# A change to a kernel

A Trainium2 kernel in raw Bass. Each change is traced through the code before it is run; then its result is given, and at the end why.

## The inputs

From the reference program:

~~~python
D_MODEL = 1024
BATCH = 1
SEQ = 256
DEPTH = 2
GRID_W = 64
CTX_LEN = 256
N_MIXERS = 4
ALPHA = (2 * DEPTH) ** 0.25
BETA = (8 * DEPTH) ** -0.25
LN_EPS = 1e-5
SHORT_CONV = 3
MOD_CHUNKS = 6
HY_ORDER = 2
HY_BANDS = 8
HY_EMB = 1 + 2 * HY_BANDS
HY_FILTER_W = 64
HY_TARGET = 1e-2
HY_FAST = 0.3
HY_SLOW = 1.5
RW_HEAD = 64
RW_HEADS = D_MODEL // RW_HEAD
RW_DECAY_LORA = 64
RW_AAA_LORA = 64
RW_GATE_LORA = 160
RW_GN_EPS = 64e-5
SSD_INNER = 2 * D_MODEL
SSD_HEAD = 64
SSD_HEADS = SSD_INNER // SSD_HEAD
SSD_STATE = 128
SSD_GROUPS = 4
SSD_CHUNK = 64
GDN_HEAD = 128
GDN_QK_HEADS = D_MODEL // GDN_HEAD
GDN_V_HEADS = 2 * GDN_QK_HEADS
GDN_CHUNK = 64
FFN_DENSE = 2816
N_EXPERTS = 8
TOP_K = 2
FFN_EXPERT = 3584
F32 = jnp.float32
kernel_name = 'hybrid_hyena_rwkv7_ssd_gdn_moe_trunk'
~~~

The reference program's inputs, by name, type and shape:

~~~text
x: float32 [1, 256, 1024]
c: float32 [1, 1024]
ctx: float32 [1, 256, 1024]
c_ctx: float32 [1024]
mod_w: float32 [2, 1024, 6144]
mod_b: float32 [2, 6144]
ln_g: float32 [2, 2, 1024]
ln_b: float32 [2, 2, 1024]
hy_w_in: float32 [1024, 3072]
hy_b_in: float32 [3072]
hy_conv_w: float32 [3, 3072]
hy_conv_b: float32 [3072]
hy_f_w1: float32 [17, 64]
hy_f_b1: float32 [64]
hy_f_w2: float32 [64, 64]
hy_f_b2: float32 [64]
hy_f_freq: float32 [2, 64]
hy_f_w3: float32 [64, 4096]
hy_decay: float32 [4, 1024]
hy_skip: float32 [2, 1024]
hy_w_out: float32 [1024, 1024]
hy_b_out: float32 [1024]
rw_mu: float32 [6, 1024]
rw_w_rkv: float32 [3, 1024, 1024]
rw_w0: float32 [2, 1024]
rw_w1: float32 [2, 1024, 64]
rw_w2: float32 [2, 64, 1024]
rw_a0: float32 [2, 1024]
rw_a1: float32 [2, 1024, 64]
rw_a2: float32 [2, 64, 1024]
rw_g1: float32 [1024, 160]
rw_g2: float32 [160, 1024]
rw_k_k: float32 [1024]
rw_k_a: float32 [1024]
rw_r_k: float32 [16, 64]
rw_lnx_g: float32 [1024]
rw_lnx_b: float32 [1024]
rw_w_out: float32 [1024, 1024]
ssd_w_in: float32 [1024, 5184]
ssd_conv_w: float32 [3, 3072]
ssd_conv_b: float32 [3072]
ssd_dt_bias: float32 [2, 32]
ssd_A_log: float32 [2, 32]
ssd_d_skip: float32 [32]
ssd_norm_g: float32 [2048]
ssd_w_out: float32 [2048, 1024]
gdn_w_in: float32 [1024, 6208]
gdn_conv_w: float32 [3, 4096]
gdn_dt_bias: float32 [2, 16]
gdn_A_log: float32 [2, 16]
gdn_norm_g: float32 [128]
gdn_w_out: float32 [2048, 1024]
ffn_w13: float32 [1, 1024, 5632]
ffn_w2: float32 [1, 2816, 1024]
moe_router: float32 [1, 1024, 8]
moe_w13: float32 [1, 8, 1024, 7168]
moe_w2: float32 [1, 8, 3584, 1024]
~~~

## The kernel

This version passes the check below. Parts that the changes do not touch are left out, as marked.

~~~python
from contextlib import ExitStack
import math
import numpy as np
import concourse.bass as bass
from concourse import mybir
F32 = mybir.dt.float32
I32 = mybir.dt.int32
U32 = mybir.dt.uint32
ALU = mybir.AluOpType
ACT = mybir.ActivationFunctionType
AXX = mybir.AxisListType.X
P = 128
D = 1024
KT = D // P
SEQ = 256
T = 2 * SEQ
NB = T // P
DEPTH = 2
ALPHA = (2 * DEPTH) ** 0.25
LN_EPS = 1e-5
HY_BANDS = 8
HY_EMB = 1 + 2 * HY_BANDS
HY_W = 64
FFN = 2816
FT = FFN // P
C = 64
HN = 64
RW_GN_EPS = 64e-5
DECAY = math.exp(-0.5)
GATE_LORA = 160
N_EXP = 8
FE = 3584
EJ = FE // 512
QN = 32
LEVELS = (2, 4, 8, 16)
RS = 2048
RN = 6
ERN = 7
ROWS = {}
# ... lines 40 to 54 left out
ROW_FILL = [96, 112, 128, 88]
def constants():
# ... lines 57 to 61 left out
    common = np.concatenate([ident, mean, same_head, same_head / HN, np.ones((P, P)),
                             np.tile(np.arange(N_EXP), (P, 1)), i[:, None] < i[None, :], np.tile(i, (P, 1))], 1)
    L = SEQ
# ... lines 65 to 86 left out
    def level(b, after_rows):
        pair = in_row // (2 * b) == in_col // (2 * b)
        r2, c2 = in_row // b % 2, in_col // b % 2
        return pair & (r2 == 1) & (c2 == 0) if after_rows else pair & (r2 == 0) & (c2 == 1)
    pos = np.arange(T) % C
    reset = [np.tile(pos != 0, (P, 1)), np.tile(pos != C - 1, (P, 1))]
# ... lines 93 to 97 left out
PER = dict(proj=8, k_copied=1, sg=2, rate=2, r_copied=1, v_copied=1, g_copied=1, ksq=1, ksum=1, kstd=1,
# ... lines 99 to 104 left out
DVE_LINKS = 36
GROUPS = dict(gates=("sg", "rate"), exps=("e_incl", "e_inv", "e_excl"), decayed_all=("r_t", "k_t", "b_t", "a_t"),
              chunk_full=("m_full", "n_full", "g_full", "y_local"), chunk_taken=("mo_ready", "nd_ready", "gt_ready"))
IN_GROUP = {name: (group, n, len(names)) for group, names in GROUPS.items() for n, name in enumerate(names)}
def _expert_steps():
    pe, act, dve = [], [], []
    for j in range(EJ):
        pe += [f"gate{j}"] + [f"turned{j - 1}"] * (j > 0) + ["shares_turned"] * (j == 4) + [f"up{j}"]
        pe += [f"y{j - 1}"] * (j > 0)
        act += [f"silu{j}"] + [f"hidden{j - 1}"] * (j > 0) + ["shareT"] * (j == 4)
        dve += ["share"] * (j == 3) + [f"h{j}"] + ["pick"] * (j == 4)
    last = EJ - 1
    pe += [f"turned{last}", f"y{last}", "gathered"] + [f"spread{o}" for o in range(4)]
    act += [f"hidden{last}", "xg"]
    dve += ["yg0", "yg1"] + [f"added{o}" for o in range(4)]
    return dict(expert_products=pe, expert_copies=act, expert_vectors=dve)
STEPS = _expert_steps()
class Chain:
    def __init__(self, eng, sem):
        self.eng, self.sem, self.n, self.base, self.off = eng, sem, 0, 0, 0
    def __call__(self, ins):
        self.n += 1
        ins.then_inc(self.sem, 1)
        self.eng.wait_ge(self.sem, self.off + self.base + self.n)
    def enter(self, i, per):
        self.base, self.n, self.per, self.off = self.base + self.n, 0, per, i * per
    def leave(self, count):
        assert self.n == self.per, (self.n, self.per)
        self.base, self.n, self.off = self.base + count * self.per, 0, 0
class Ring:
    def __init__(self, eng, loaded):
        self.eng, self.loaded, self.n, self.it16, self.free = eng, loaded, 0, 0, {}
    def slot_to_load(self, done):
        slot, self.n = self.n % RN, self.n + 1
        if slot in self.free:
            self.eng.wait_ge(*self.free[slot])
        self.free[slot] = done
        return slot
    def loaded_slot(self):
        n, self.n = self.n, self.n + 1
        self.eng.wait_ge(self.loaded[n % RN], self.it16 + 16 * (n // RN + 1))
        return n % RN
# ... lines 147 to 160 left out
    def read_loop(self, chunks, body):
        rounds, start = chunks // RN, self.n
        with self.eng.Fori(0, rounds) as i:
            self.it16 = i * 16
            for j in range(RN):
                body(i * RN + j)
        self.it16, self.n = 0, start + rounds * RN
        for c in range(rounds * RN, chunks):
            body(c)
def with_loop(eng, n, body):
    rounds, rest = divmod(n, RN)
    with eng.Fori(0, rounds) as i:
        for j in range(RN):
            body(i * RN + j, j)
    for j in range(rest):
        body(rounds * RN + j, j)
def build(nc, a, out, consts, upto=99, dump=None):
    ctx = ExitStack()
    with ctx, nc.allow_non_contiguous_dma(reason="a few short columns"):
        sems = {}
        def sem(name):
            name = IN_GROUP.get(name, (name,))[0]
            if name not in sems:
                sems[name] = ctx.enter_context(nc.semaphore(name))
            return sems[name]
        arena = ctx.enter_context(nc.sbuf_tensor("arena", [P, 53000], F32))
        bank = [ctx.enter_context(nc.psum_tensor(f"bank{i}", [P, 512], F32)) for i in range(8)]
        at = [0]
        def mark(n=None):
            if n is not None:
                at[0] = n
            return at[0]
        def sb(*shape):
            n = int(np.prod(shape))
            v = arena[:, at[0]:at[0] + n]
            at[0] += n
            assert at[0] <= 53000, at[0]
            if len(shape) == 2:
                v = v.rearrange("p (a b) -> p a b", b=shape[1])
            if len(shape) == 3:
                v = v.rearrange("p (a b c) -> p a b c", b=shape[1], c=shape[2])
            return v
        common = sb(7 * P + N_EXP)
        expert_no = common[:, 5 * P:5 * P + N_EXP]
        before, slot_no = common[:, 5 * P + N_EXP:6 * P + N_EXP], common[:, 6 * P + N_EXP:]
        ident, meanm, heads1, heads64, ones = (common[:, P * j:P * (j + 1)] for j in range(5))
# ... lines 207 to 209 left out
        eps = sb(4)
        xt_at = mark()
        XT = sb(KT, T)
        table = mark()
        sb(3400)
        UT = sb(KT, T)
# ... lines 216 to 224 left out
        ZT = sb(NB, D)
        KSP = sb(8, D)
# ... lines 227 to 240 left out
        Y = UT.rearrange("p a b -> p (a b)").rearrange("p (s f d) -> p s f d", s=2, f=4)
# ... lines 242 to 245 left out
        H = Hf.rearrange("p (f t) -> p f t", t=T)
        SQ = sb(KT, T)
# ... lines 248 to 259 left out
        UP = sb(KT, 2, SEQ + 2)
        XX, XM = sb(KT, T), sb(KT, T)
        pair_end = mark()
        XK, XV, XR = sb(KT, T), sb(KT, T), sb(KT, SEQ)
        HW, HA, G1a, G1b = sb(T), sb(T), sb(SEQ), sb(SEQ)
        YT = sb(KT, SEQ)
# ... lines 266 to 272 left out
        Kf, KK, KS, Vf, Vt, Rf, Gf = sb(T), sb(T), sb(T), sb(T), sb(NB, P), sb(SEQ), sb(SEQ)
        At, Bt, Kt = ([sb(T), sb(T)] for _ in range(3))
        Rt = [sb(SEQ), sb(SEQ)]
        DC, KD = [sb(8), sb(8)], sb(SEQ)
        SG, AS = [sb(T), sb(T)], [sb(T), sb(T)]
        CS, EP, EN, EX = sb(T), sb(T), sb(T), sb(T)
# ... lines 279 to 281 left out
        ARR = [sb(NB, P) for _ in range(2)]
        TT = [[sb(NB, P) for _ in range(2)] for _ in range(2)]
        Q = [sb(NB, P) for _ in range(2)]
        WU = [[t[d].rearrange("p (b c) -> p b c", c=P) for t in (At, Kt)] for d in range(2)]
        MO, ND = [sb(8, C) for _ in range(2)], [sb(8, C) for _ in range(2)]
        GT = [sb(SEQ) for _ in range(2)]
        ST = [sb(8, C) for _ in range(2)]
        YF, YS, YN = sb(SEQ), sb(SEQ), sb(SEQ)
        assert mark() <= pair_end, (mark(), pair_end)
        mark(table)
        XTOK = sb(2, D)
# ... lines 293 to 303 left out
        UTOK = sb(2, D)
        HTOK = [sb(512), sb(512)]
# ... lines 306 to 309 left out
        OUT = sb(2, D)
        XG = sb(KT, P)
        HT = [sb(4, P), sb(4, P)]
        YG = sb(D)
# ... lines 314 to 317 left out
        def col(name, j):
            tile, first, n = ROWS[name]
            assert j < n
            return vec[:, tile * P + first + j:tile * P + first + j + 1]
        def mv(layer, chunk, k, s):
            return modv[layer][:, chunk * KT + k, 1 - s:2 - s]
# ... lines 324 to 327 left out
        def dcol(name, i):
            tile, first, n = ROWS[name]
            return vec[:, bass.ds(tile * P + first + i, 1)]
        def each4(m):
            return m.unsqueeze(1).to_broadcast([P, 4, P])
        def b4(b):
            return bank[b][:, :].rearrange("p (b c) -> p b c", b=4)
        def each4q(m):
            return m.unsqueeze(1).to_broadcast([m.shape[0], NB, QN])
        def quarter(q):
            return slice(QN * q, QN * q + QN)
        def packed(b):
            return bank[b][:, 0:P].rearrange("p (b c) -> p b c", b=NB)
        JOINED = (4, 6)
        def c4(b):
            return bank[b][:, 0:4 * C].rearrange("p (b c) -> p b c", b=4)
        def hd(h):
            return slice(HN * h, HN * h + HN)
        def waiter(eng, i):
            def w(name, c):
                if name in IN_GROUP:
                    _, n, size = IN_GROUP[name]
                    eng.wait_ge(sem(name), i * 2 * size + (c - 1) * size + n + 1)
                else:
                    eng.wait_ge(sem(name), i * PER[name] + c)
            return w
        def settle(eng):
            eng.sem_inc(sem("settled"), 1)
        def step(eng, steps, name, item):
            eng.wait_ge(sem(steps), (item + 1) * len(STEPS[steps]) + STEPS[steps].index(name) + 1)
        CHUNKS = [[0, 1, 2, 3, 4, 5, 6, 7], [3, 2, 1, 0, 7, 6, 5, 4]]
# ... lines 359 to 364 left out
            def load(name, dst, src, n=16):
                sp.dma_start(dst, src).then_inc(sem(name), 16)
# ... lines 367 to 387 left out
            def load_mod(layer):
                w = a["mod_w"][layer].rearrange("(k p) n -> p k n", p=P)
                ld.load_loop(24, lambda c: (sem("mod_full"), c + 1 + 24 * layer),
                             lambda c, s: sp.dma_start(ring[s].rearrange("p (k n) -> p k n", n=256),
                                                       w[:, :, bass.ds(c * 256, 256)]).then_inc(w_loaded[s], 16))
            def load_cols(w, n, name, first=0):
                w = w.rearrange("(k p) n -> p k n", p=P)
                for c in range(n):
                    s = ld.slot_to_load((sem(name), first + 2 * c + 2))
                    sp.dma_start(ring[s].rearrange("p (k n) -> p k n", n=256), w[:, :, c * 256:(c + 1) * 256])\
                        .then_inc(w_loaded[s], 16)
# ... lines 399 to 404 left out
                def load13(f, s):
                    dst = ring[s].rearrange("p (h k n) -> p h k n", h=2, n=P)
                    sp.dma_start(dst[:, 0], w13[:, :, 0, bass.ds(f * P, P)]).then_inc(w_loaded[s], 16)
                    sp.dma_start(dst[:, 1], w13[:, :, 1, bass.ds(f * P, P)]).then_inc(up_loaded[s], 16)
# ... lines 409 to 471 left out
        def _(pe):
# ... lines 473 to 526 left out
                def body(c):
                    s = rg.loaded_slot()
                    pe.wait_ge(sem("mod_taken"), c + 1 + 30 * layer)
                    w = ring[s].rearrange("p (k n) -> p k n", n=256)
                    for k in range(KT):
                        last = pe.matmul(bank[s][0:2, 0:256], silu_c[:, k, :], w[:, k, :], start=(k == 0),
                                         stop=(k == KT - 1))
                    last.then_inc(sem("mod_full"), 1)
# ... lines 535 to 540 left out
            def layer_norm(n, width=T):
                cols = slice(T - width, T)
                pe.wait_ge(sem("residual_done"), 8 * n)
                for k in range(KT):
                    last = pe.matmul(bank[0][:, 0:width], meanm, XT[:, k, cols], start=(k == 0), stop=(k == KT - 1))
                last.then_inc(sem("ln_mean"), 1)
                for k in range(KT):
                    pe.wait_ge(sem("ln_square"), 8 * (n - 1) + k + 1)
                    last = pe.matmul(bank[1][:, 0:width], meanm, SQ[:, k, 0:width], start=(k == 0), stop=(k == KT - 1))
                last.then_inc(sem("ln_var"), 1)
            if upto >= 2:
                pe.wait_ge(sem("u_ready"), 1)
                def turn_v(m):
                    pe.wait_ge(sem("conv_done"), m + 1)
                    if m >= 2:
                        pe.wait_ge(sem("v_taken"), m - 1)
                    for t in range(NB):
                        last = pe.transpose(bank[4 + m % 2][:, t * P:(t + 1) * P], cv[m % 2][:, t * P:(t + 1) * P], ident)
                    last.then_inc(sem("v_turned"), 1)
# ... lines 560 to 570 left out
                for n in range(2):
                    X = [X1, X2][n]
# ... lines 573 to 583 left out
                    def forward(g):
                        half, s = g // 2, g % 2
                        if g + 4 * n >= 1:
                            pe.wait_ge(sem("bins_taken"), g + 4 * n)
                        for f in range(4):
                            for tt in range(2):
                                last = pe.matmul(bank[f][:, :], fwd[:, tt, f * P:(f + 1) * P],
                                                 ZT[:, 2 * s + tt, half * 512:half * 512 + 512],
                                                 start=(tt == 0), stop=(tt == 1))
                        last.then_inc(sem("bins_full"), 1)
                    def inverse(g):
                        half, s = g // 2, g % 2
                        pe.wait_ge(sem("product_ready"), 4 * n + g + 1)
                        for ct in range(4):
                            if 16 * n + 4 * g + ct >= 4:
                                pe.wait_ge(sem("long_taken"), 16 * n + 4 * g + ct - 3)
                            for f in range(4):
                                last = pe.matmul(bank[4 + ct][:, 0:SEQ], Y[:, g % 2, f, ct * P:(ct + 1) * P],
                                                 inv[:, f, :], start=(f == 0), stop=(f == 3))
                            last.then_inc(sem("long_full"), 1)
# ... lines 604 to 621 left out
                def hidden(f):
                    s = rg.loaded_slot()
                    b = 2 * (s % 2)
                    pe.wait_ge(up_loaded[s], rg.it16 + 16 * ((rg.n - 1 - ffn_start) // RN + 1))
                    pe.wait_ge(sem("hidden_taken"), f + 1)
                    w = ring[s].rearrange("p (h k n) -> p h k n", h=2, n=P)
                    for h in range(2):
                        for k in range(KT):
                            last = pe.matmul(bank[b + h][:, :], w[:, h, k, :], UT[:, k, :], start=(k == 0),
                                             stop=(k == KT - 1))
                    last.then_inc(sem("hidden_full"), 1)
# ... lines 633 to 662 left out
                                         stop=(k == KT - 1))
                last.then_inc(sem("lora_full"), 1)
            if upto >= 5:
                pe.sem_inc(sem("stage_free"), 1)
                pe.wait_ge(sem("lora_taken"), 4)
                pe.wait_ge(sem("ld_table1"), 32)
                with pe.Fori(0, KT) as i:
                    w = waiter(pe, i)
                    mm = pe.matmul
                    pe.wait_ge(sem("ld_pair"), i * 80 + 80)
                    w("pair_done", 1)
                    for k in range(KT):
                        last = mm(bank[0][:, :], wst[:, 1, k, :], XK[:, k, :], start=(k == 0), stop=(k == KT - 1))
                    last.then_inc(sem("proj"), 1)
                    for d in range(2):
                        r = hd(d)
                        mm(bank[3 + d][:, :], w2s[r, :], HW[r, :], start=True, stop=True).then_inc(sem("proj"), 1)
                        mm(bank[5 + d][:, :], a2s[r, :], HA[r, :], start=True, stop=True).then_inc(sem("proj"), 1)
                    for k in range(KT):
                        last = mm(bank[2][:, 0:SEQ], wst[:, 0, k, :], XR[:, k, :], start=(k == 0), stop=(k == KT - 1))
                    last.then_inc(sem("proj"), 1)
                    for k in range(KT):
                        last = mm(bank[1][:, :], wst[:, 2, k, :], XV[:, k, :], start=(k == 0), stop=(k == KT - 1))
                    last.then_inc(sem("proj"), 1)
                    mm(bank[7][:, 0:SEQ], g2a, G1a, start=True, stop=False)
                    mm(bank[7][:, 0:SEQ], g2b[0:32, :], G1b[0:32, :], start=False, stop=True).then_inc(sem("proj"), 1)
                    w("k_copied", 1)
                    w("ksq", 1)
                    mm(bank[0][:, :], heads1, KS, start=True, stop=True).then_inc(sem("ksum"), 1)
                    w("v_copied", 1)
                    for b in range(NB):
                        last = pe.transpose(bank[1][:, b * P:(b + 1) * P], Vf[:, b * P:(b + 1) * P], ident)
                    last.then_inc(sem("vt_full"), 1)
                    pe.wait_ge(sem("proj"), i * 8 + 8)
                    pe.sem_inc(sem("stage_free"), 1)
                    w("sg", 2)
                    w("rate", 2)
                    w("r_copied", 1)
                    w("g_copied", 1)
                    w("vt_ready", 1)
                    w("kstd", 1)
                    for d in range(2):
                        for j, (src, name) in enumerate(((At, "a_t"), (Bt, "b_t"), (Kt, "k_t"))):
                            w(name, d + 1)
                            if d == 1:
                                (w("z1_ready", 2), w("wu_ready", 2), w("mo_ready", 1), w("nd_ready", 1), w("gt_ready", 1))
                            for b in range(NB):
                                last = pe.transpose(bank[2 + j][:, b * P:(b + 1) * P], src[d][:, b * P:(b + 1) * P], ident)
                            last.then_inc(sem("tr_full"), 1)
                        w("r_t", d + 1)
                        for kind in range(3):
                            for h in range(2):
# ... lines 715 to 719 left out
                                for b in range(NB):
# ... lines 721 to 726 left out
                                    else:
                                        src = (Bt, Kt)[b // 2][d]
                                        lhs, rhs = src[r, SEQ + rs.start:SEQ + rs.stop], Rt[d][r, rs]
                                    last = mm(ps[:, cs], lhs, rhs, start=True, stop=True)
                                last.then_inc(sem("sc"), 1)
                        for lv in range(len(LEVELS)):
                            n0 = 10 * d + 2 * lv
                            for h in range(2):
# ... lines 735 to 740 left out
                                for b in range(NB):
                                    for q in range(4):
                                        last = mm(bank[h][quarter(q), b * QN:b * QN + QN], App[h][quarter(q), b, :],
                                                  TTp[h][quarter(q), b, :], start=True, stop=True)
                                last.then_inc(sem("y_full"), 1)
                            if lv == 0:
                                w("sc_taken", 6 * d + 4)
                                for h in range(2):
                                    for b in range(NB):
                                        last = mm(bank[5][:, (NB * h + b) * C:(NB * h + b + 1) * C], AakT[h][:, b, :],
                                                  Vt[:, b, hd(h)], start=True, stop=True)
                                    last.then_inc(sem("z1_full"), 1)
                            for h in range(2):
                                w("y_ready", n0 + h + 1)
                                settle(pe)
                                for b in range(NB):
                                    for q in range(4):
                                        last = mm(bank[JOINED[h]][quarter(q), b * QN:b * QN + QN], Yp[h][quarter(q), b, :],
                                                  TMp[h][quarter(q), b, :], start=True, stop=True)
                                last.then_inc(sem("z_full"), 1)
                        for h in range(2):
                            w("merged", 10 * d + 7 + h)
                            settle(pe)
                            for b in range(NB):
                                for s_ in range(2):
                                    late, early = quarter(2 * s_ + 1 - d), quarter(2 * s_ + d)
                                    last = mm(bank[h][early, b * QN:b * QN + QN], Aoff[h][late, b, :], TTp[h][late, b, :],
                                              start=True, stop=True)
                            last.then_inc(sem("y_full"), 1)
                        for h in range(2):
                            w("y_ready", 10 * d + 9 + h)
                            settle(pe)
                            for b in range(NB):
                                for s_ in range(2):
                                    early = quarter(2 * s_ + d)
                                    last = mm(bank[JOINED[h]][early, b * QN:b * QN + QN], TMp[h][early, b, :],
                                              Yp[h][early, b, :], start=True, stop=True)
                            last.then_inc(sem("z_full"), 1)
# ... lines 779 to 834 left out
                    w("bonus_in", 1)
                    mm(bank[2][:, 0:SEQ], heads1, KD, start=True, stop=True).then_inc(sem("bonus_full"), 1)
                    w("y_copied", 1)
                    mm(bank[0][:, 0:SEQ], heads64, YF, start=True, stop=True).then_inc(sem("gn_mean"), 1)
                    w("gn_sq", 1)
                    mm(bank[1][:, 0:SEQ], heads64, YS, start=True, stop=True).then_inc(sem("gn_var"), 1)
                pe.wait_ge(sem("pair_done"), KT + 1)
            if upto >= 6:
# ... lines 843 to 889 left out
                def gather(item):
                    step(pe, "expert_vectors", "pick", item - 1)
                    for k in range(KT):
                        for tt in range(2):
                            last = pe.matmul(bank[6 + k // 4][:, (k % 4) * P:(k % 4) * P + P],
                                             UTOK[:, tt, k * P:(k + 1) * P], pick[:, tt, :], start=(tt == 0), stop=(tt == 1))
                    last.then_inc(sem("expert_products"), 1)
                def loaded(q, item):
                    s = (q + 3) % ERN
                    before_ = sum((c + 3) % ERN == s for c in range(q))
                    pe.wait_ge(sem(f"ew_loaded{s}"), 48 * item + 16 * (before_ + 1))
                    return ering[s]
                def hidden_products(j, r, item):
                    w_ = loaded(3 * j + r, item)
                    b = 2 * (j % 2) + r
                    if j == 0 and r == 0:
                        step(pe, "expert_copies", "xg", item - 1)
                    if j < 2:
                        step(pe, "expert_vectors", f"added{b}", item - 1)
                    else:
                        step(pe, "expert_vectors", f"h{j - 2}", item)
                    for k in range(KT):
                        last = pe.matmul(bank[b][:, :], XG[:, k, :], w_[:, k, :], start=(k == 0), stop=(k == KT - 1))
                    last.then_inc(sem("expert_products"), 1)
                def turn_hidden(j, item):
                    step(pe, "expert_vectors", f"h{j}", item)
                    if j:
                        step(pe, "expert_copies", f"hidden{j - 1}", item)
                    for f in range(4):
                        last = pe.transpose(bank[6][:, f * P:f * P + P], HTOK[j % 2][:, f * P:f * P + P], ident)
                    last.then_inc(sem("expert_products"), 1)
                def down_products(j, item):
                    w_ = loaded(3 * j + 2, item).rearrange("p a b -> p (a b)").rearrange("p (a b) -> p a b", b=D)
                    step(pe, "expert_copies", f"hidden{j}", item)
                    for f in range(4):
                        for half in range(2):
                            last = pe.matmul(bank[4 + half][:, :], HT[j % 2][:, f, :], w_[:, f, half * 512:half * 512 + 512],
                                             start=(j == 0 and f == 0), stop=(j == EJ - 1 and f == 3))
                    last.then_inc(sem("expert_products"), 1)
# ... lines 929 to 960 left out
        def _(act):
# ... lines 962 to 966 left out
            for k in range(KT):
                act.wait_ge(pe_x, k + 1)
                act.copy(XT[:, k, :], bank[1 + k % 4][:, :]).then_inc(sem("x_taken"), 1)
            act.wait_ge(sem("ld_filter"), 16 * 9)
            act.activation(dec[0:1, :], dec[0:1, :], ACT.Abs).then_inc(sem("decay_abs"), 1)
# ... lines 972 to 974 left out
            for n in range(2):
# ... lines 976 to 982 left out
                for o in range(8):
                    act.wait_ge(sem("spectrum_full"), 8 * n + o + 1)
                    c, f, half = o // 4, o // 2 % 2, o % 2
                    act.copy(KSP[:, 4 * n + 2 * c + f, half * 512:half * 512 + 512], bank[o][:, :])\
                        .then_inc(sem("spectrum_taken"), 1)
            def modulation(layer):
                dst = [mod_rows0, mod_rows1][layer]
                act.sem_inc(sem("mod_taken"), 6)
                def round_(c0, j):
                    act.wait_ge(sem("mod_full"), c0 + j + 1 + 24 * layer)
                    b = (ring_start[layer] + j) % RN
                    act.copy(dst[0:2, bass.ds((c0 + j) * 256, 256)], bank[b][0:2, 0:256]).then_inc(sem("mod_taken"), 1)
                with act.Fori(0, 4) as i:
                    for j in range(RN):
                        round_(i * RN, j)
            modulation(0)
            def layer_norm(n, layer, j, width=T):
                cols = slice(T - width, T)
                for k in range(KT):
                    act.wait_ge(sem("ln_centred"), 8 * (n - 1) + k + 1)
                    act.activation(SQ[:, k, 0:width], XT[:, k, cols], ACT.Square).then_inc(sem("ln_square"), 1)
                act.wait_ge(sem("ln_var"), n)
                act.activation(std[:, 0:width], bank[1][:, 0:width], ACT.Sqrt, bias=eps[:, 0:1]).then_inc(sem("ln_std"), 1)
                for k in range(KT):
                    act.wait_ge(sem("ln_scaled"), 8 * (n - 1) + k + 1)
                    act.activation(XT[:, k, cols], XT[:, k, cols], ACT.Identity,
                                   bias=col("ln_b", (2 * layer + j) * KT + k)).then_inc(sem("ln_done"), 1)
            if upto >= 2:
                for m in range(24):
# ... lines 1012 to 1014 left out
                    act.activation(pad[m % 2][:, :, 1:SEQ + 1], bank[m % 4][:, :].rearrange("p (s t) -> p s t", s=2),
                                   ACT.Identity, bias=col("hy_b_in", m)).then_inc(sem("proj_taken"), 1)
                    if 1 <= m <= KT:
                        act.wait_ge(sem("v_turned"), m)
                        act.copy(ZT[:, :, (m - 1) * P:m * P], bank[4 + (m - 1) % 2][:, :].rearrange("p (t c) -> p t c", t=NB))\
                            .then_inc(sem("v_taken"), 1)
                for k in range(KT):
                    act.wait_ge(sem("z_turned"), k + 1)
                    act.copy(ZT[:, :, k * P:(k + 1) * P], bank[k % 4][:, :].rearrange("p (t c) -> p t c", t=NB))\
                        .then_inc(sem("z_taken"), 1)
                layer_norm(1, 0, 0)
# ... lines 1026 to 1033 left out
            if upto >= 4:
                act.wait_ge(sem("lora_full"), 1)
                act.activation(HW, bank[0][:, :], ACT.Tanh).then_inc(sem("lora_taken"), 1)
                act.wait_ge(sem("lora_full"), 2)
                act.copy(HA, bank[1][:, :]).then_inc(sem("lora_taken"), 1)
                act.wait_ge(sem("lora_full"), 3)
                act.activation(G1a, bank[2][:, 0:SEQ], ACT.Sigmoid).then_inc(sem("lora_taken"), 1)
                act.activation(G1b[0:32, :], bank[3][0:32, 0:SEQ], ACT.Sigmoid).then_inc(sem("lora_taken"), 1)
            if upto >= 5:
                with act.Fori(0, KT) as i:
                    w = waiter(act, i)
                    w("proj", 1)
                    w("pair_done", 1)
                    act.copy(Kf, bank[0][:, :]).then_inc(sem("k_copied"), 1)
                    for d in range(2):
                        w("proj", 2 * d + 2)
                        act.activation(SG[d], bank[3 + d][:, :], ACT.Sigmoid, bias=dcol("rw_w0", i + 8 * d))\
                            .then_inc(sem("sg"), 1)
                        w("proj", 2 * d + 3)
                        act.activation(AS[d], bank[5 + d][:, :], ACT.Sigmoid, bias=dcol("rw_a0", i + 8 * d))\
                            .then_inc(sem("rate"), 1)
                    w("proj", 6)
                    act.copy(Rf, bank[2][:, 0:SEQ]).then_inc(sem("r_copied"), 1)
                    w("proj", 7)
                    act.copy(Vf, bank[1][:, :]).then_inc(sem("v_copied"), 1)
                    w("proj", 8)
                    act.copy(Gf, bank[7][:, 0:SEQ]).then_inc(sem("g_copied"), 1)
                    w("ksum", 1)
                    act.activation(KS, bank[0][:, :], ACT.Sqrt, bias=eps[:, 2:3]).then_inc(sem("kstd"), 1)
                    w("vt_full", 1)
                    act.copy(Vt, b4(1)).then_inc(sem("vt_ready"), 1)
                    for d in range(2):
                        w("decayed", d + 1)
                        if d == 1:
                            w("k_t", 1)
                            w("r_t", 1)
                        act.activation(EP, CS, ACT.Exp, scale=-DECAY).then_inc(sem("e_incl"), 1)
                        act.activation(EN, CS, ACT.Exp, scale=DECAY).then_inc(sem("e_inv"), 1)
                        w("excl", d + 1)
                        act.activation(EX, SG[d], ACT.Exp, scale=-DECAY).then_inc(sem("e_excl"), 1)
                    for d in range(2):
                        w("tr_full", 3 * d + 1)
                        for h in range(2):
                            if d == 1:
                                w("wu_full", h + 1)
                            act.copy(Q[h][:, :, 0:C], b4(2)[:, :, hd(h)]).then_inc(sem("q_ready"), 1)
                        w("tr_full", 3 * d + 2)
                        if d == 1:
                            w("n_full", 1)
                        act.copy(Btok, b4(3)).then_inc(sem("bk_ready"), 1)
                        w("tr_full", 3 * d + 3)
                        act.copy(Ktok, b4(4)).then_inc(sem("bk_ready"), 1)
                        for h in range(2):
                            w("sc_taken", 6 * d + h + 1)
                            for s_ in range(2):
                                late, early = quarter(2 * s_ + 1 - d), quarter(2 * s_ + d)
                                last = act.copy(Aoff[h][late, :, :], b4(h)[late, :, early])
                            last.then_inc(sem("off_ready"), 1)
                        for n in range(10 * d + 1, 10 * d + 11):
                            h = (n - 1) % 2
                            w("y_full", n)
                            if n > 2:
                                w("z_full", n - 2)
                            act.copy(Yp[h], packed(h)).then_inc(sem("y_ready"), 1)
                            if n == 10 * d + 2:
                                w("z1_full", 2 * d + 2)
                                for g in range(2):
                                    act.copy(Q[g][:, :, C:P], bank[5][:, g * NB * C:(g + 1) * NB * C]
                                             .rearrange("p (b c) -> p b c", b=NB)).then_inc(sem("z1_ready"), 1)
                        for h in range(2):
                            w("wu_full", 2 * d + h + 1)
                            act.copy(WU[d][h], b4(2 + h)).then_inc(sem("wu_ready"), 1)
                    w("out_y", 1)
                    act.copy(YF, bank[7][:, 0:SEQ]).then_inc(sem("y_copied"), 1)
                    w("gn_cent", 1)
                    act.activation(YS, YN, ACT.Square).then_inc(sem("gn_sq"), 1)
                    w("gn_var", 1)
                    act.activation(YS, bank[1][:, 0:SEQ], ACT.Sqrt, bias=eps[:, 1:2]).then_inc(sem("gn_std"), 1)
            if upto >= 6:
                layer_norm(3, 1, 0, SEQ)
            if upto >= 7:
                act.wait_ge(sem("tok_full"), 1)
                for tt in range(2):
                    for h in range(2):
                        act.copy(XTOK[:, tt, h * 512:h * 512 + 512], bank[1 + 2 * tt + h][:, :]).then_inc(sem("tok_taken"), 1)
                act.wait_ge(sem("gap"), 1)
                act.activation(w12[:, :, 1:2], w12[:, :, 0:1], ACT.Exp).then_inc(sem("gap_exp"), 1)
                for tt in range(2):
                    for h in range(2):
                        act.wait_ge(sem("tok_full"), 2 if 2 * tt + h < 3 else 3)
                        act.copy(UTOK[:, tt, h * 512:h * 512 + 512], bank[(5, 6, 7, 1)[2 * tt + h]][:, :])\
                            .then_inc(sem("tok_taken"), 1)
                for n in range(6):
                    act.wait_ge(sem("row_full"), 4 * n + 4)
                    row = (rowG, rowg, rowb)[n // 2]
                    act.copy(row[:, (n % 2) * 512:(n % 2) * 512 + 512], bank[2 + n][:, :]).then_inc(sem("row_taken"), 1)
                def copy_gathered(item):
                    step(act, "expert_products", "gathered", item - 1)
                    for g in range(2):
                        last = act.copy(XG[:, 4 * g:4 * g + 4, :].rearrange("p a b -> p (a b)"), bank[6 + g][:, :])
                    last.then_inc(sem("expert_copies"), 1)
                def copy_hidden(j, item):
                    step(act, "expert_products", f"turned{j}", item)
                    act.copy(HT[j % 2].rearrange("p a b -> p (a b)"), bank[6][:, :]).then_inc(sem("expert_copies"), 1)
                act.sem_inc(sem("expert_copies"), len(STEPS["expert_copies"]) - 1)
                copy_gathered(0)
                act.wait_ge(sem("passes_ready"), 1)
                n_passes = act.value_load(passes[0:1, 0:1], min_val=1, max_val=2)
                with act.Fori(0, n_passes) as p:
                    with act.Fori(0, N_EXP) as e:
                        item = p * N_EXP + e
                        for j in range(EJ):
# ... lines 1146 to 1150 left out
                            if j == 4:
                                step(act, "expert_products", "shares_turned", item)
                                act.copy(shareT.rearrange("p a b -> p (a b)"), bank[7][:, 0:2 * P])\
                                    .then_inc(sem("expert_copies"), 1)
                        copy_hidden(EJ - 1, item)
# ... lines 1156 to 1164 left out
        def _(pool):
# ... lines 1166 to 1188 left out
            if upto >= 5:
                pool.wait_ge(sem("ld_table1"), 32)
                with pool.Fori(0, KT) as i:
                    w = waiter(pool, i)
                    w("kk_raw", 1)
                    pool.tensor_tensor(KS, KK, KK, ALU.mult).then_inc(sem("ksq"), 1)
                    for d in range(2):
                        w("decayed", d + 1)
                        pool.tensor_tensor(SG[d], CS, SG[d], ALU.subtract).then_inc(sem("excl"), 1)
                        w("kk_ready", 1)
                        w("rate_used", d + 1)
                        pool.tensor_tensor(AS[d], KK, AS[d], ALU.mult).then_inc(sem("b_raw"), 1)
        @block.vector
        def _(dve):
# ... lines 1203 to 1246 left out
            def modulation(layer):
                dve.wait_ge(sem("mod_turned"), layer + 1)
                name = f"mod_b{layer}"
                tile, first, n = ROWS[name]
                bias = vec[:, tile * P + first:tile * P + first + n]
                ps = bank[6][:, 0:96].rearrange("p (j s) -> p j s", s=2)
                for s in range(2):
                    link(dve.tensor_tensor(modv[layer][:, :, s], ps[:, :, s], bias, ALU.add))
                for ch in (1, 4):
                    v = modv[layer][:, ch * KT:(ch + 1) * KT, :]
                    link(dve.tensor_scalar(v, v, 1.0, None, ALU.add))
            modulation(0)
            def modulate(layer, first, streams=(0, 1)):
                for k in range(KT):
                    for s in streams:
                        last = dve.tensor_scalar(UT[:, k, seg[s]], XT[:, k, seg[s]], mv(layer, first + 1, k, s),
                                                 mv(layer, first, k, s), ALU.mult, ALU.add)
                last.then_inc(sem("u_ready"), 1)
            def layer_norm(n, layer, j, width=T):
# ... lines 1266 to 1277 left out
                dve.wait_ge(sem("ln_done"), 8 * n)
            def residual(n, layer, gate, bias, b0, streams=(0, 1)):
                for m in range(KT):
                    dve.wait_ge(sem("out_full"), 8 * (n - 1) + m + 1)
# ... lines 1282 to 1292 left out
            if upto >= 2:
# ... lines 1294 to 1331 left out
                def gating(n, g):
                    half, s = g // 2, g % 2
                    X = [X1, X2][n]
                    for ct in range(4):
                        dve.wait_ge(sem("long_full"), 16 * n + 4 * g + ct + 1)
                        x = X[:, 4 * half + ct, seg[s]]
                        dve.tensor_tensor(x, x, bank[4 + ct][:, 0:SEQ], ALU.mult).then_inc(sem("long_taken"), 1)
# ... lines 1339 to 1350 left out
                def hid(f, j):
                    dve.wait_ge(sem("sil_ready"), f + 1)
                    dve.tensor_tensor(Hf[:, bass.ds(f * T, T)], sil[j % 2],
                                      bank[2 * ((ffn_start + j) % 2) + 1][:, :], ALU.mult).then_inc(sem("hidden_mult"), 1)
                    dve.wait_ge(sem("hidden_mult"), f + 1)
                    dve.sem_inc(sem("hidden_taken"), 1)
                    dve.sem_inc(sem("sil_free"), 1)
# ... lines 1358 to 1361 left out
            if upto >= 4:
# ... lines 1363 to 1368 left out
                def two(v):
                    return v.rearrange("p (s t) -> p s t", s=2)
                for k in range(KT):
                    dve.tensor_tensor(two(XX[:, k, :]), UP[:, k, :, 0:SEQ], UP[:, k, :, 2:SEQ + 2], ALU.add)
                link(dve.memset(eps[:, 3:4], 0.0))
                for k in range(KT):
                    last = dve.scalar_tensor_tensor(out=two(XX[:, k, :]), in0=two(XX[:, k, :]), scalar=0.5,
                                                    in1=UP[:, k, :, 1:SEQ + 1], op0=ALU.mult, op1=ALU.subtract)
                link(last)
                def mix(dst, j):
                    for k in range(KT):
                        last = dve.scalar_tensor_tensor(out=two(dst[:, k, :]), in0=two(XX[:, k, :]),
                                                        scalar=col("rw_mu", j * KT + k), in1=UP[:, k, :, 1:SEQ + 1],
                                                        op0=ALU.mult, op1=ALU.add)
                    return last
                def mix_x(dst, j):
                    for k in range(KT):
                        last = dve.scalar_tensor_tensor(out=dst[:, k, 0:SEQ], in0=XX[:, k, seg[1]],
                                                        scalar=col("rw_mu", j * KT + k), in1=UP[:, k, 1, 1:SEQ + 1],
                                                        op0=ALU.mult, op1=ALU.add)
                    return last
                mix(XM, 1).then_inc(sem("xm_ready"), 1)
                mix(XK, 2)
                dve.wait_ge(sem("lora_full"), 1)
                mix(XM, 4).then_inc(sem("xm_ready"), 1)
                mix(XV, 3)
                dve.wait_ge(sem("lora_full"), 2)
                mix_x(XM, 5).then_inc(sem("xm_ready"), 1)
                link(mix_x(XR, 0))
                tile, first, n = ROWS["rw_k_a"]
                link(dve.tensor_scalar(one_ka, vec[:, tile * P + first:tile * P + first + n], -1.0, 1.0, ALU.mult, ALU.add))
                dve.wait_ge(sem("lora_full"), 3)
                for d in range(2):
                    for h in range(2):
                        last = dve.memset(TT[d][h], 0.0)
                link(last)
                dve.sem_inc(sem("pair_done"), 1)
            if upto >= 5:
                dve.wait_ge(sem("ld_table1"), 32)
                with dve.Fori(0, KT) as i:
                    w = waiter(dve, i)
                    link.enter(i, DVE_LINKS)
                    w("k_copied", 1)
                    dve.tensor_scalar(KK, Kf, dcol("rw_k_k", i), None, ALU.mult).then_inc(sem("kk_raw"), 1)
                    w("kstd", 1)
                    link(dve.reciprocal(KS, KS))
                    w("kk_raw", 1)
                    dve.tensor_tensor(KK, KK, KS, ALU.mult).then_inc(sem("kk_ready"), 1)
                    w("kk_ready", 1)
                    for d in range(2):
                        w("sg", d + 1)
                        if d == 1:
                            w("e_inv", 1)
                            w("excl", 1)
                        if d == 0:
                            dve.tensor_tensor_scan(CS, reset[0], SG[0], 0.0, ALU.mult, ALU.add).then_inc(sem("decayed"), 1)
                        else:
                            dve.tensor_tensor_scan(CS[:, ::-1], reset[1][:, ::-1], SG[1][:, ::-1], 0.0, ALU.mult,
                                                   ALU.add).then_inc(sem("decayed"), 1)
                        w("rate", d + 1)
                        dve.tensor_scalar(Kt[d], AS[d], dcol("rw_k_a", i), one_ka[:, bass.ds(i, 1)], ALU.mult, ALU.add)\
                            .then_inc(sem("rate_used"), 1)
                        w("rate_used", d + 1)
                        link(dve.tensor_tensor(Kt[d], Kt[d], Kf, ALU.mult))
                        if d == 0:
                            link(dve.tensor_copy(KD, Kt[0][:, seg[1]]))
                        else:
                            link(dve.tensor_tensor(KD, KD, Kt[1][:, seg[1]], ALU.add))
                        w("e_incl", d + 1)
                        w("r_copied", 1)
                        last_col = C - 1 if d == 0 else 0
                        link(dve.tensor_copy(DC[d], EP.rearrange("p (c t) -> p c t", t=C)[:, :, last_col]))
                        dve.tensor_tensor(Rt[d], Rf, EP[:, seg[1]], ALU.mult).then_inc(sem("r_t"), 1)
                        w("e_inv", d + 1)
                        dve.tensor_tensor(Kt[d], Kt[d], EN, ALU.mult).then_inc(sem("k_t"), 1)
                        w("b_raw", d + 1)
                        dve.tensor_tensor(Bt[d], AS[d], EN, ALU.mult).then_inc(sem("b_t"), 1)
                        w("e_excl", d + 1)
                        dve.scalar_tensor_tensor(out=At[d], in0=KK, scalar=-1.0, in1=EX, op0=ALU.mult, op1=ALU.mult)\
                            .then_inc(sem("a_t"), 1)
                        w("b_t", d + 1)
                        w("k_t", d + 1)
                        w("r_t", d + 1)
                        w("a_t", d + 1)
                    link(dve.tensor_tensor(KD, KD, Rf, ALU.mult))
                    dve.tensor_scalar(KD, KD, dcol("rw_r_k", i), None, ALU.mult).then_inc(sem("bonus_in"), 1)
                    for d in range(2):
                        for h in range(2):
                            w("sc", 6 * d + h + 1)
                            for q in range(4):
                                r = quarter(q)
                                last = dve.tensor_tensor(App[h][r, :, :], b4(h)[r, :, r], each4q(strict32[d][r, :]), ALU.mult)
                            last.then_inc(sem("sc_taken"), 1)
                            w("sc_taken", 6 * d + h + 1)
# ... lines 1463 to 1466 left out
                        for h in range(2):
                            w("sc", 6 * d + 3 + h)
                            dve.tensor_tensor(AakT[h], b4(5 + h), each4(strict[1 - d]), ALU.mult)\
                                .then_inc(sem("sc_taken"), 1)
                        for h in range(2):
                            w("sc", 6 * d + 5 + h)
                            dve.tensor_tensor(ARR[h], b4(2 + h), each4(incl_t[d]), ALU.mult)\
                                .then_inc(sem("sc_taken"), 1)
                        for lv in range(len(LEVELS)):
# ... lines 1476 to 1515 left out
                    w("bonus_full", 1)
                    link(dve.tensor_tensor(KD, bank[2][:, 0:SEQ], Vf[:, seg[1]], ALU.mult))
                    w("gn_mean", 1)
                    dve.tensor_tensor(YN, YF, bank[0][:, 0:SEQ], ALU.subtract).then_inc(sem("gn_cent"), 1)
                    w("gn_cent", 1)
                    w("gn_std", 1)
                    link(dve.reciprocal(YS, YS))
                    link(dve.scalar_tensor_tensor(out=YN, in0=YN, scalar=dcol("rw_lnx_g", i), in1=YS, op0=ALU.mult,
                                                  op1=ALU.mult))
# ... lines 1525 to 1568 left out
                def choose(item):
                    for tt in range(2):
                        last = dve.tensor_scalar(pick[:, tt, :], slot_no, slots[:, tt, bass.ds(item, 1)], None, ALU.is_equal)
                    last.then_inc(sem("expert_vectors"), 1)
# ... lines 1573 to 1625 left out
_INS = ["x", "c", "ctx", "c_ctx", "mod_w", "mod_b", "ln_g", "ln_b", "hy_w_in", "hy_b_in", "hy_conv_w", "hy_conv_b",
# ... lines 1627 to 1630 left out
def kernel(**inputs):
# ... lines 1632 to 1635 left out
    for name in _INS:
        v = np.ascontiguousarray(inputs[name])
        arrays[f"in_{name}_dram"] = v
        args[name] = nc.dram_tensor(f"in_{name}_dram", v.shape, mybir.dt.from_np(v.dtype), kind="ExternalInput").ap()
    consts = []
    for n, v in enumerate(constants()):
        arrays[f"const_{n}_dram"] = v
        consts.append(nc.dram_tensor(f"const_{n}_dram", v.shape, mybir.dt.from_np(v.dtype), kind="ExternalInput").ap())
    out = nc.dram_tensor("out_0_dram", (1, SEQ, D), F32, kind="ExternalOutput").ap()
# ... lines 1645 to 1648 left out
~~~

## The check

Each version is built for the chip and then run in the instruction-level simulator with its race detector on. The run must end, and the outputs must be finite and agree with the reference within bounds. A version can fail by a data race, a semaphore race, a deadlock, NaN or inf, wrong values, a read of memory that it has not written, or a refusal by the build. The simulator fills memory that was never written with NaN and refuses most reads of bytes that still belong to an earlier tile.

## Change 1, to the kernel above

~~~diff
--- before.py
+++ after.py
@@ -681,14 +681,14 @@
                     for k in range(KT):
                         last = mm(bank[2][:, 0:SEQ], wst[:, 0, k, :], XR[:, k, :], start=(k == 0), stop=(k == KT - 1))
                     last.then_inc(sem("proj"), 1)
+                    w("k_copied", 1)
+                    w("ksq", 1)
+                    mm(bank[0][:, :], heads1, KS, start=True, stop=True).then_inc(sem("ksum"), 1)
                     for k in range(KT):
                         last = mm(bank[1][:, :], wst[:, 2, k, :], XV[:, k, :], start=(k == 0), stop=(k == KT - 1))
                     last.then_inc(sem("proj"), 1)
                     mm(bank[7][:, 0:SEQ], g2a, G1a, start=True, stop=False)
                     mm(bank[7][:, 0:SEQ], g2b[0:32, :], G1b[0:32, :], start=False, stop=True).then_inc(sem("proj"), 1)
-                    w("k_copied", 1)
-                    w("ksq", 1)
-                    mm(bank[0][:, :], heads1, KS, start=True, stop=True).then_inc(sem("ksum"), 1)
                     w("v_copied", 1)
                     for b in range(NB):
                         last = pe.transpose(bank[1][:, b * P:(b + 1) * P], Vf[:, b * P:(b + 1) * P], ident)
@@ -1052,17 +1052,12 @@
                         w("proj", 2 * d + 3)
                         act.activation(AS[d], bank[5 + d][:, :], ACT.Sigmoid, bias=dcol("rw_a0", i + 8 * d))\
                             .then_inc(sem("rate"), 1)
-                    w("proj", 6)
-                    act.copy(Rf, bank[2][:, 0:SEQ]).then_inc(sem("r_copied"), 1)
-                    w("proj", 7)
-                    act.copy(Vf, bank[1][:, :]).then_inc(sem("v_copied"), 1)
-                    w("proj", 8)
-                    act.copy(Gf, bank[7][:, 0:SEQ]).then_inc(sem("g_copied"), 1)
-                    w("ksum", 1)
-                    act.activation(KS, bank[0][:, :], ACT.Sqrt, bias=eps[:, 2:3]).then_inc(sem("kstd"), 1)
-                    w("vt_full", 1)
-                    act.copy(Vt, b4(1)).then_inc(sem("vt_ready"), 1)
                     for d in range(2):
+                        if d == 1:
+                            w("proj", 6)
+                            act.copy(Rf, bank[2][:, 0:SEQ]).then_inc(sem("r_copied"), 1)
+                            w("ksum", 1)
+                            act.activation(KS, bank[0][:, :], ACT.Sqrt, bias=eps[:, 2:3]).then_inc(sem("kstd"), 1)
                         w("decayed", d + 1)
                         if d == 1:
                             w("k_t", 1)
@@ -1071,6 +1066,12 @@
                         act.activation(EN, CS, ACT.Exp, scale=DECAY).then_inc(sem("e_inv"), 1)
                         w("excl", d + 1)
                         act.activation(EX, SG[d], ACT.Exp, scale=-DECAY).then_inc(sem("e_excl"), 1)
+                    w("proj", 7)
+                    act.copy(Vf, bank[1][:, :]).then_inc(sem("v_copied"), 1)
+                    w("proj", 8)
+                    act.copy(Gf, bank[7][:, 0:SEQ]).then_inc(sem("g_copied"), 1)
+                    w("vt_full", 1)
+                    act.copy(Vt, b4(1)).then_inc(sem("vt_ready"), 1)
                     for d in range(2):
                         w("tr_full", 3 * d + 1)
                         for h in range(2):
@@ -1410,11 +1411,6 @@
                     link.enter(i, DVE_LINKS)
                     w("k_copied", 1)
                     dve.tensor_scalar(KK, Kf, dcol("rw_k_k", i), None, ALU.mult).then_inc(sem("kk_raw"), 1)
-                    w("kstd", 1)
-                    link(dve.reciprocal(KS, KS))
-                    w("kk_raw", 1)
-                    dve.tensor_tensor(KK, KK, KS, ALU.mult).then_inc(sem("kk_ready"), 1)
-                    w("kk_ready", 1)
                     for d in range(2):
                         w("sg", d + 1)
                         if d == 1:
@@ -1434,6 +1430,12 @@
                             link(dve.tensor_copy(KD, Kt[0][:, seg[1]]))
                         else:
                             link(dve.tensor_tensor(KD, KD, Kt[1][:, seg[1]], ALU.add))
+                        if d == 0:
+                            w("kstd", 1)
+                            link(dve.reciprocal(KS, KS))
+                            w("kk_raw", 1)
+                            dve.tensor_tensor(KK, KK, KS, ALU.mult).then_inc(sem("kk_ready"), 1)
+                            w("kk_ready", 1)
                         w("e_incl", d + 1)
                         w("r_copied", 1)
                         last_col = C - 1 if d == 0 else 0
~~~

### Trace

1. Hunks in order.
 - PE, `build` loop `pe.Fori(0, KT)`: the `ksum` matmul (`bank[0]`, `heads1`, `KS`) and its waits `k_copied`, `ksq` move ahead of the V and G projections (`bank[1]`, `bank[7]`, `proj` 7 and 8).
 - ACT, removal: copies of `Rf`, `Vf`, `Gf`, the Sqrt into `KS` and the copy to `Vt` leave their place before the exps. Re-entry: the `Rf` copy and the Sqrt go to the head of the `d == 1` trip.
 - ACT, second addition: `Vf`, `Gf`, `Vt` (`bank[1]`, `bank[7]`, `bank[1]`) follow both exp trips.
 - DVE: `reciprocal(KS)` and the KK product with their waits leave the head of the loop.
 - DVE: the same five lines return in trip `d == 0` after the `KD` copy, before `w("e_incl", 1)`.

2. PE order. `proj` still rises 1 (K), 2 to 5 (the w/a products), 6 (R), 7 (V), 8 (G), so every waiter's number names the same product. New `w("k_copied", 1)` needs ACT's first copy, which waits only `proj` 1 and `pair_done`. `w("ksq", 1)` needs Pool, which waits `kk_raw`, which DVE gives after `k_copied`. None of these needs `proj` 7 or 8. `bank[0]` is rewritten only after `k_copied`, so ACT's read of it is over. The wait chain closes.

3. Can the three-way loop among ACT, DVE and Pool lock? Pair i = 0, by hand:
 - ACT: `Kf`; SG/AS for both directions on `proj` 2 to 5 (gates = 4); then trip d = 0 waits `decayed` 1.
 - DVE: `kk_raw`; `sg` 1; scan of `SG[0]` gives `decayed` 1; `rate` 1; `rate_used` 1; `Kt[0]`, `KD`; waits `kstd` 1.
 - Pool: `ksq` 1; `decayed` 1; subtract gives `excl` 1, before it waits for `kk_ready` 1.
 - ACT: `EP`, `EN` (exps 1, 2), `excl` 1 is met without `kk_ready`, `EX` (exps 3). Trip d = 1: `proj` 6, `Rf`, `ksum` 1, Sqrt, `kstd` 1. Only after that does it wait `decayed` 2.
 - DVE: reciprocal, `kk_ready` 1; `e_incl` 1 and `r_copied` 1 are already met; `r_t`, `k_t`.
 - Pool: `kk_ready` 1, `rate_used` 1, gives `b_raw` 1. DVE: `b_t`, `a_t`, then trip d = 1: `e_inv` 1, `excl` 1, scan, `decayed` 2.
 - ACT: `decayed` 2, `k_t` 1, `r_t` 1, exps 4 and 5; Pool `excl` 2; exps 6. DVE meets its remaining waits.
 The deciding place is that both `r_copied` and `kstd` precede ACT's `w("decayed", 2)`. No cycle.

4. PE against the delayed V copy. PE waits `v_copied` after issuing `proj` 8. ACT reaches that copy after exps 6, whose needs in step 3 include no PE signal beyond `proj` 6 and `ksum`. PE then makes `vt_full`; ACT has `proj` 7, `proj` 8, then `vt_full`, then `vt_ready`. PE's `w("g_copied", 1)` comes after the transposes and ACT copies `Gf` before waiting `vt_full`. `stage_free` depends on `proj` i*8+8, unaffected by ACT's delay. No lock.

5. Buffers `KS` and `KK`. Pool writes `KS` (`ksq`), PE reads it (`ksum`), ACT overwrites after `w("ksum", 1)`, DVE inverts after `w("kstd", 1)`. The link wait settles the reciprocal before the product reads it. The product overwrites `KK`: Pool's read of the raw `KK` is behind `ksq`, `ksum`, `kstd`. `At[0]` reads `KK` after `w("kk_ready", 1)`, and Pool's `AS[d]` product waits `kk_ready` itself. Does anything on DVE read the normalised `KK` between loop head and the new place? The scan, `Kt` and `KD` lines do not.

6. `CS`, `EP`, `EN`, `EX` between directions. The d = 1 scan overwrites `CS` after `e_inv` 1 and `excl` 1, covering ACT's two reads and Pool's read. ACT's second `EP`/`EN`/`EX` writes follow `decayed` 2; DVE issued that scan after `w("b_t")`, `w("k_t")`, `w("r_t")`, `w("a_t")` of trip 0, and the `DC` read of `EP` was linked. All readers are done.

7. Who lost an ordering when `kstd` moved? Before, `kstd` came after `v_copied` and `g_copied` on ACT, and DVE inherited both. Now DVE's reads of `Vf` in the bonus line and of whatever uses `Gf` must be ordered otherwise. DVE waits `bonus_full`, and PE issued that matmul after `w("v_copied", 1)` and `w("g_copied", 1)`. The order passes through PE. `Rf` is covered by `w("r_copied", 1)` before `Rt[d]`.

8. PSUM. The d-loop transposes write `bank[2]` to `bank[4]`; before them PE waits `sg` 2, `rate` 2, `r_copied`, covering ACT's reads of 2 to 6. `bank[0]` reuse is behind `kstd`, `bank[1]` behind `vt_ready`, `bank[7]` behind `g_copied`. The V transposes over `bank[1]` wait `v_copied`. The Trainium skill asks for ordering by bank and quadrant between engines, and each pair has a wait. V products on `bank[1]` may run while ACT reads `bank[0]`: separate banks.

9. Counts. The reciprocal is still one link per pair, since `if d == 0` runs once, so `DVE_LINKS = 36` holds for `link.leave`; each link waits its own next value. `gates` rises sg, rate, sg, rate; `exps` rises incl, inv, excl twice; `decayed_all` rises r, k, b, a twice. All keep their single writer and order. `w("e_incl", 1)` may now find exps at 3 rather than 1, harmless for a ge wait on the ascending count of one engine. `kstd`, `ksum`, `r_copied` and the rest still rise once per pair.

10. Carry-over, pair 3 and pair 7. `Vf`, `Gf`, `Vt`, `Rf` are overwritten after ACT's `w("pair_done", 1)` at the loop head, i.e. `pair_done` ≥ 4 at i = 3 and ≥ 8 at i = 7, still in front of them all. The last `pair_done` increment lies in left-out lines that the diff does not alter. Can late `Vt` or the exp buffers clash with scratch laid out in left-out lines 279 to 281? The first products into later scratch come after PE's `w("vt_ready", 1)`, which is now behind both exp trips, a stronger order than before. Lines 266 to 272 are unseen, but `mark() <= pair_end` keeps this block away from `XK`, `XV`, `XR`, `HW`, which later projections read.

11. Operands. No new instruction or operand appears; Pool still touches only SBUF. Sqrt now sits between Exp groups on ACT; the Trainium skill says the back end places a table load before each activation that needs one, which costs time, not values.

12. Weighing. No fault was found. The riskiest change is DVE waiting `kstd` inside trip 0 while ACT is already in the exps; it is closed by Pool giving `excl` 1 before `kk_ready` and by ACT placing `kstd` before `w("decayed", d + 1)` of d = 1. The lost `v_copied`/`g_copied` order is restored through PE's waits. The forecast is that the version runs to the end with the same values.

Verdict before the run: it passes the check (chance of passing: 93 in 100).

### Result

The version passed the check.

## Why change 1 passed

A near version deadlocked:

~~~text
DeadlockException: Deadlock detected!
simulate(): machine quiescent with 18 timeline(s) still parked — deadlock:
  Core 0: ACT waits for DVE, DVE waits for ACT.
  The program has branches, so an instruction said to be still to come may never run.
  Core 0: ACT is stuck at I-4576 (Activation, kernel.py:1065): decayed (Sem232) is 0 and must be >
~~~

From that version to this one:

~~~diff
--- before.py
+++ after.py
@@ -1412,9 +1412,4 @@
                     w("k_copied", 1)
                     dve.tensor_scalar(KK, Kf, dcol("rw_k_k", i), None, ALU.mult).then_inc(sem("kk_raw"), 1)
-                    w("kstd", 1)
-                    link(dve.reciprocal(KS, KS))
-                    w("kk_raw", 1)
-                    dve.tensor_tensor(KK, KK, KS, ALU.mult).then_inc(sem("kk_ready"), 1)
-                    w("kk_ready", 1)
                     for d in range(2):
                         w("sg", d + 1)
@@ -1436,4 +1431,10 @@
                         else:
                             link(dve.tensor_tensor(KD, KD, Kt[1][:, seg[1]], ALU.add))
+                        if d == 0:
+                            w("kstd", 1)
+                            link(dve.reciprocal(KS, KS))
+                            w("kk_raw", 1)
+                            dve.tensor_tensor(KK, KK, KS, ALU.mult).then_inc(sem("kk_ready"), 1)
+                            w("kk_ready", 1)
                         w("e_incl", d + 1)
                         w("r_copied", 1)
~~~

The easiest break is a cycle between ACT and DVE. ACT now gives `kstd` only at the head of its `d == 1` trip, after trip 0 has waited `w("decayed", d + 1)`. DVE must therefore issue the `reset[0]` scan, which increments `decayed`, before it waits `w("kstd", 1)`. The moved block, placed under `if d == 0:` after the `KD` copy, does that.

The other side also closes. ACT's trip 0 needs `excl` 1, which Pool gives before its own `w("kk_ready", 1)`. ACT then issues the `Rf` copy and the Sqrt before it waits for `decayed` 2, so DVE gets both `kstd` and `r_copied` while still in trip 0.

The near version kept `w("kstd", 1)` in front of DVE's direction loop. There DVE waited for the Sqrt and ACT waited for the scan. Its message says this: "ACT waits for DVE, DVE waits for ACT", with ACT stuck because "decayed (Sem232) is 0". The message does not name DVE's wait; the differing lines make it `kstd`.

The deciding rule comes from the code: each engine's waits stand in its own program order, so no engine may wait for a signal whose producer needs one that this engine gives only later.

The trace in hindsight. The forecast was right. Step 3 decided it: it ran pair 0 over ACT, DVE and Pool, with PE's side in steps 2 and 4, and found `decayed` 1 given before DVE's `kstd` wait, and `kstd` and `r_copied` given before ACT's wait for `decayed` 2. Recounting `gates` 4, `exps` 3 then 6, and `pair_done` 4 and 8 at pairs 3 and 7 gives the same numbers.

One clause of step 4 is false: it calls `stage_free` unaffected by ACT's delay. PE's `pe.sem_inc(sem("stage_free"), 1)` stands after `w("v_copied", 1)` and the V transposes in PE's program order, so ACT's later V copy delays it. ACT reaches that copy without needing this increment, so the finding of no lock stands.

Step 7's order for `Gf`, and step 10's last `pair_done` increment and scratch layout, rested partly on left-out lines. The pass settles these doubts for the simulator's run only; it settles nothing about a chip.

To carry over. When a producer such as the Sqrt behind `kstd` moves past another wait on its engine, check that the consumer's wait has moved behind whatever signal that new wait needs, and replay one loop trip over every engine involved.
